# A change to a kernel

A Trainium2 kernel in raw Bass. Each change is traced through the code before it is run; then its result is given, and at the end why.

## The inputs

From the reference program:

~~~python
D_MODEL = 1024
BATCH = 1
SEQ = 2048
DEPTH = 1
DEC_BATCH = 1
DEC_SEQ = 32
PAST_LEN = 2048
CHUNK = 64
CONV_DIM = D_MODEL // 2
CONV_W = 3
N_HEADS = 8
HEAD_DIM = 64
ATT_DIM = N_HEADS * HEAD_DIM
QBLOCK = 128
FORGET_BIAS = 2.0
LN_EPS = 1e-5
ALPHA = (2.0 * DEPTH) ** 0.25
BETA = (8.0 * DEPTH) ** -0.25
IN_COLS = 4 * CONV_DIM + 3 * ATT_DIM + N_HEADS + ATT_DIM + 2 * D_MODEL
kernel_name = "hybrid_shortconv_fox_stream_step"
_drawn_inputs = setup_inputs
def setup_inputs(seed: int = 0) -> dict:
    key = jax.random.key(seed)
    ks = jax.random.split(key, 18)
    n = jax.random.normal
    f32 = jnp.float32
    return {
        "x_prompt": n(ks[0], (BATCH, SEQ, D_MODEL), f32),
        "x_sample": n(ks[1], (DEC_BATCH, DEC_SEQ, D_MODEL), f32),
        "cache_k": n(ks[2], (DEPTH, DEC_BATCH, PAST_LEN, N_HEADS, HEAD_DIM), f32),
        "cache_v": n(ks[3], (DEPTH, DEC_BATCH, PAST_LEN, N_HEADS, HEAD_DIM), f32),
        "cache_logf": jax.nn.log_sigmoid(FORGET_BIAS + n(ks[4], (DEPTH, DEC_BATCH, PAST_LEN, N_HEADS), f32)),
        "state_conv": n(ks[5], (DEPTH, DEC_BATCH, CONV_W - 1, CONV_DIM), f32),
        "ln_in_g": 1.0 + 0.02 * n(ks[6], (D_MODEL,), f32),
        "ln_in_b": 0.02 * n(ks[7], (D_MODEL,), f32),
        "w_in": n(ks[8], (DEPTH, D_MODEL, IN_COLS), f32) * D_MODEL ** -0.5,
        "b_f": FORGET_BIAS + 0.1 * n(ks[9], (DEPTH, N_HEADS), f32),
        "conv_w": n(ks[10], (DEPTH, CONV_W, CONV_DIM), f32) * CONV_W ** -0.5,
        "w_proj_a": n(ks[11], (DEPTH, CONV_DIM, D_MODEL), f32) * (CONV_DIM ** -0.5 * BETA),
        "w_proj_b": n(ks[12], (DEPTH, ATT_DIM, D_MODEL), f32) * (ATT_DIM ** -0.5 * BETA),
        "w_out": n(ks[13], (DEPTH, D_MODEL, D_MODEL), f32) * (D_MODEL ** -0.5 * BETA),
        "ln_g": 1.0 + 0.02 * n(ks[14], (DEPTH, D_MODEL), f32),
        "ln_b": 0.02 * n(ks[15], (DEPTH, D_MODEL), f32),
    }
def setup_inputs(seed=0):
    import zlib
    import numpy as np
    out = dict(_drawn_inputs(seed))
    spreads = {}
    factors = {'cache_k': 6.839,
     'cache_v': 5.028,
     'cache_logf': 8.0,
     'state_conv': 4.178,
     'ln_g': 2.875,
     'ln_b': 2.865}
    for name, (base, spread) in spreads.items():
        noise = np.random.default_rng([zlib.crc32(name.encode()), seed]).standard_normal(out[name].shape)
        drawn = base * np.exp(spread * noise) if base else spread * noise
        out[name] = __import__('jax').numpy.asarray(drawn.astype(out[name].dtype))
    for name, factor in factors.items():
        out[name] = (out[name] * factor).astype(out[name].dtype)
    return out
~~~

## The kernel

This version passes the check below. Parts that the changes do not touch are left out, as marked.

~~~python
from contextlib import ExitStack
import concourse.bass as bass
from concourse import mybir
F32 = mybir.dt.float32
F32R = mybir.dt.float32r
BF16 = mybir.dt.bfloat16
ALU = mybir.AluOpType
ACT = mybir.ActivationFunctionType
AX_X = mybir.AxisListType.X
P = 128
D = 1024
KT = D // P
SEQ = 2048
DEC = 32
PAST = 2048
T = SEQ + DEC
CH = 416
NCH = T // CH
SUB = CH // 4
TAIL = SEQ - (NCH - 1) * CH
H = 8
HD = 64
ATT = H * HD
CONV = 512
CW = 3
NB = SEQ // P
QW = 512
NQ = SEQ // QW
# ... lines 29 to 36 left out
HK = KT // 2
# ... lines 38 to 50 left out
def build(nc, x_prompt, x_sample, cache_k, cache_v, cache_logf, state_conv, ln_in, w_tiles, w_f, b_f,
# ... lines 52 to 60 left out
        return nc.dram_tensor(name, shape, F32, kind="Internal").ap()
# ... lines 62 to 64 left out
        vh=dram("v_hi", (T, ATT)), vl=dram("v_lo", (T, ATT)),
# ... lines 66 to 71 left out
    g_out = [nc.alloc_semaphore(name=f"g_out{i}") for i in range(2)]
    lead = lead_tensors(nc)
# ... lines 74 to 79 left out
def tools(nc, ctx, held, tag):
    def sb(name, shape, dt=F32):
        return ctx.enter_context(nc.sbuf_tensor(f"{tag}_{name}", shape, dt))
    def pb(name, shape=(P, 512), dt=F32):
        return ctx.enter_context(nc.psum_tensor(f"{tag}_{name}", list(shape), dt))
    def sem(name):
        held.append(nc.alloc_semaphore(name=f"{tag}_{name}"))
        return held[-1]
# ... lines 88 to 92 left out
    def __call__(self, name, shape, at, dt=F32):
# ... lines 94 to 97 left out
    sb, me = Place(nc, "at"), Stage()
    me.main = sb("main", [P, 2, 4, SEQ], 0, F32R)
    me.km = [sb(f"km{i}", [HD + 4, SEQ], (20480, 43072)[i], F32R) for i in range(2)]
    me.qm = [sb(f"qm{i}", [HD + 4, SEQ], (22528, 45120)[i], F32R) for i in range(2)]
    me.max_in1, me.main_in, me.v_in, me.rows_in = (
        nc.alloc_semaphore(name=f"at_{x}") for x in ("max_in1", "lead_main_in", "lead_v_in", "lead_rows_in"))
# ... lines 104 to 139 left out
        for what, before in (("k", 2), ("v", 1)):
# ... lines 141 to 157 left out
def front(nc, held, s, g_out, lead, x_prompt, x_sample, ln_in, w_tiles, w_f, b_f, conv_w, cache_logf, state_conv, ident, causal,
          k_prompt, v_prompt, logf_prompt, conv_prompt, k_sample, v_sample, logf_sample, conv_sample):
    with ExitStack() as ctx:
        _, pb, sem = tools(nc, ctx, held, "fr")
        sb = Place(nc, "fr")
# ... lines 163 to 192 left out
        v0 = [lead.main[:, 0, 2 + x].rearrange("p (b c) -> p b c", c=P) for x in range(2)]
# ... lines 194 to 235 left out
        lead_in, lead_ones, lead_consts = sem("lead_in"), sem("lead_ones"), sem("lead_consts")
# ... lines 237 to 287 left out
        def _(sp):
            def load_x(n):
                at = GT * (n // NBLK) + P * (n % NBLK)
                rows, q = norm_rows(n), x_in[n % NBLK]
                if n >= NBLK:
                    before = n - NBLK if n < NBLK + 3 else n - 3
# ... lines 294 to 338 left out
            def rows_out(i, what, to, to_sample):
                sp.wait_ge(t_read, uses[what, i, 1] + 1)
# ... lines 341 to 348 left out
            def v_split_out(i, n):
# ... lines 350 to 353 left out
                for to, of in (("vh", oh), ("vl", ol)):
                    src = of[:, n % 2, :].bitcast(F32).rearrange("p (a c) -> p a c", a=NBLK)
# ... lines 356 to 359 left out
            def load_lead():
                sp.wait_ge(x_lo, NPRO * NG)
                sp.wait_ge(ol_done, 4 * 9 + 2)
                for to, of in ((km0, s["kh"]), (qm0, s["qh"])):
                    sp.dma_start(to[0:HD, :].bitcast(F32), of[0:HD, 0:SEQ]).then_inc(lead_in, 16)
                sp.wait_ge(ck_out, 32 * NG)
                sp.wait_ge(lead_ones, 2)
                sp.dma_start(km0[HD:HD + 2, :].bitcast(F32), s["ck"][:, 0:1, 0:SEQ].rearrange("a h t -> a (h t)"))\
                  .then_inc(lead_in, 16)
                sp.wait_ge(lr_out, 32 * NG + 16)
                sp.dma_start(mask[:, :], causal).then_inc(lead_in, 16)
            def load_lead_main(n):
# ... lines 372 to 384 stand in the diff
                    sp.dma_start(qm0[HD + 2 + i:HD + 3 + i, :].bitcast(F32).rearrange("a (t q) -> a t q", q=P),
                                 neg_rows[i * NB:(i + 1) * NB, :]).then_inc(lead.rows_in, 16)
            def load_lead_next():
                sp.wait_ge(lead_ones, 7)
                rows = slice(HD, 2 * HD)
                for to, of in ((km1[0:HD, :], s["kh"][rows, 0:SEQ]), (qm1[0:HD, :], s["qh"][rows, 0:SEQ]),
                               (km1[HD:HD + 2, :], s["ck"][:, 1:2, 0:SEQ].rearrange("a h t -> a (h t)"))):
                    sp.dma_start(to.bitcast(F32), of).then_inc(lead.max_in1, 16)
# ... lines 393 to 410 left out
            for i in range(NSETS + 2):
# ... lines 412 to 467 left out
                if i % PER == 4 and i < NSETS:
                    sp.wait_ge(flo_done, g + 1)
                    n = GT if g < NG - 1 else LAST_PROMPT
                    for x, of in enumerate((fz, fe)):
                        sp.dma_start(s["ck"][x, :, g * GT:g * GT + n], of[:, 0:n]).then_inc(ck_out, 16)
# ... lines 473 to 485 left out
                if n is not None:
# ... lines 487 to 489 left out
                if i == 2 * PER + 14:
                    sp.wait_ge(past_lo, 2)
                    for x, of in enumerate(past_h):
                        at = SEQ + x * PAST // 2
                        sp.dma_start(s["ck"][0, :, at:at + PAST // 2], of[:, :]).then_inc(ck_out, 16)
                    sp.dma_start(s["ck"][1, :, SEQ:SEQ + PAST], past_c[:, :]).then_inc(ck_out, 16)
                    for x, of in enumerate((fz, fe)):
                        sp.dma_start(s["ck"][x, :, SEQ + PAST:CKW], of[:, LAST_PROMPT:LAST_VALID]).then_inc(ck_out, 16)
                if i == 2 * PER + 10:
                    load_lead()
# ... lines 500 to 506 stand in the diff
                sp.wait_ge(h_out[b], 16 * NG)
            sp.wait_ge(oh_out[0], 64 * 4 * NG)
# ... lines 509 to 515 left out
        def _(pe):
            def product(i, idx):
# ... lines 518 to 535 left out
                for k in range(HK):
                    first = idx in (0, 1, 4, 5) and k == 0
# ... lines 538 to 571 left out
            def forget(g):
# ... lines 573 to 578 left out
                for c, parts in enumerate((((0, 0), (2, HK)), ((3, 0), (6, HK)))):
                    for n, (slot, at) in enumerate(parts):
                        for k in range(HK):
                            first = n == 0 and k == 0
# ... lines 583 to 909 left out
        def _(dve):
# ... lines 911 to 1059 left out
            for i in range(NSETS + 2):
# ... lines 1061 to 1199 left out
                if i == 2 * PER + 11:
                    dve.wait_ge(past_sum, 4)
                    tail = slice(LAST_PROMPT, LAST_VALID)
                    dve.tensor_tensor_scan(fcum[:, tail], ones[:, 0:1].broadcast_to([H, DEC]), flf[:, tail], past_c[:, PAST - 1:PAST],
                                           ALU.mult, ALU.add).then_inc(summed, 1)
                if i == 2 * PER + 13:
                    dve.wait_ge(summed, NG + 1)
                    for half in range(2):
                        dve.wait_ge(past_hi, half + 1)
                        at = slice(half * PAST // 2, (half + 1) * PAST // 2)
                        dve.scalar_tensor_tensor(out=past_c[:, at].bitcast(F32R), in0=past_c[:, at], scalar=-8.0,
                                                 in1=past_h[half][:, :], op0=ALU.mult, op1=ALU.subtract)
                    dve.wait_ge(fhi_done, NG + 1)
                    tail = slice(LAST_PROMPT, LAST_VALID)
                    dve.scalar_tensor_tensor(out=fe[:, tail].bitcast(F32R), in0=fcum[:, tail], scalar=-8.0, in1=fz[:, tail],
                                             op0=ALU.mult, op1=ALU.subtract).then_inc(past_lo, 2)
        @block.gpsimd
        def _(pool):
# ... lines 1218 to 1226 left out
            pool.wait_ge(x_lo, NPRO * NG)
            for t in (km0, qm0):
                pool.memset(t[HD:HD + 4, :].bitcast(F32), 1.0).then_inc(lead_ones, 1)
# ... lines 1230 to 1239 stand in the diff
            pool.memset(km1[HD:HD + 4, :].bitcast(F32), 1.0).then_inc(lead_ones, 1)
            for idx in (0, 2, 5):
                pool.wait_ge(w_lo[idx], NSETS)
            pool.memset(qm1[HD:HD + 4, :].bitcast(F32), 1.0).then_inc(lead_ones, 1)
def project(pe, out, parts):
    for i, (w_hi, w_lo, x_hi, x_lo) in enumerate(parts):
        pe.matmul(out, w_hi, x_hi, start=(i == 0), stop=False)
        pe.matmul(out, w_hi, x_lo, start=False, stop=False)
        last = pe.matmul(out, w_lo, x_hi, start=False, stop=(i == len(parts) - 1))
    return last
def rest(nc, held, s, g_out, lead, cache_k, cache_v, causal, blocks, wpa_tiles, wpb_tiles, w_out, ln_in, ln_out, y_prompt, y_sample):
    with ExitStack() as ctx:
        att = prompt_attention(nc, held, s, g_out, lead, causal)
        sam = sample_attention(nc, held, s, att, cache_k, cache_v, blocks)
        mrg = merge(nc, held, s, g_out, att, sam, wpa_tiles, wpb_tiles)
# ... lines 1255 to 1283 left out
def prompt_attention(nc, held, s, g_out, lead, causal):
    st_ = Stage()
    with ExitStack() as ctx:
        _, pb, sem = tools(nc, ctx, held, "at")
        sb = Place(nc, "at")
        HR = HD + 4
        main = lead.main
        km = lead.km + [sb("km2", [HR, SEQ], 16384, F32R)]
        qm = lead.qm + [sb("qm2", [HR, SEQ], 26624, F32R)]
        RING = 4
        wide_mask = sb("wide_mask", [P, QW], 28672)
        p_hi = sb("p_hi", [P, RING, QW], 30720, F32R)
        p_lo = sb("p_lo", [P, RING, QW], 32768, F32R)
        zb = sb("zb", [HD, 2, SEQ], 34880)
        y = sb("y", [HD + 1, 2, SEQ], 38976)
        rcp_all = sb("rcp_all", [HD, SEQ], 18432)
        y_hi = sb("y_hi", [HD, NQ, QW], 24576, F32R)
        y_lo = sb("y_lo", [HD, NQ, QW], 47168, F32R)
        mask = sb("mask", [P, P], 49344)
        eye, eye_b, mask_b = lead.eye, lead.eye_b, lead.mask_b
        piece_max, row_max, neg_max, neg_rows = lead.piece_max, lead.row_max, lead.neg_max, lead.neg_rows
# ... lines 1305 to 1311 stand in the diff
        const_in, ones_set = sem("const_in"), sem("ones_set")
        main_in = [sem(f"main_in{i}") for i in range(2)]
        max_in = [sem("max_in0"), lead.max_in1, sem("max_in2")]
        m_in = [sem(f"m_in{i}") for i in range(3)]
        s_done = sem("s_done")
        p_done = sem("p_done")
        lo_done = sem("lo_done")
        pv_done = sem("pv_done")
        unit_done = sem("unit_done")
# ... lines 1321 to 1327 stand in the diff
        y_scaled = sem("y_scaled")
        y_gated, yh_done, yl_done = sem("y_gated"), sem("yh_done"), sem("yl_done")
        y_out = [sem(f"y_out{i}") for i in range(NQ)]
        steps = [(q, kb) for q in range(NQ) for kb in range(4 * q + 4)]
        NS = len(steps)
        ends = [steps.index((q, 4 * q + 3)) for q in range(NQ)]
        units = [(i, c) for i in range(NB) for c in range(i // 4 + 1)]
        NU = len(units)
# ... lines 1336 to 1345 stand in the diff
        st_.rows_done = rows_done
        st_.all_p, st_.all_pv, st_.all_read = (lo_done, NS * H + RING), (pv_done, NS * H + RING), (o_read, NQ * H + 2)
        st_.head6_done = pv_done, NS * (H - 1) + RING
        st_.scaled, st_.gated = (y_scaled, NQ * H), (y_gated, NQ * H)
        st_.highs, st_.lows = (yh_done, NQ * H), (yl_done, NQ * H)
        st_.head6_lows = yl_done, NQ * (H - 1)
# ... lines 1352 to 1357 left out
        def y_store(sp, h, q):
            sp.wait_ge(yl_done, NQ * h + q + 1)
            for to, of in ((s["ybh"], y_hi), (s["ybl"], y_lo)):
# ... lines 1361 to 1378 stand in the diff
            def load_max(h):
                rows, m = slice(h * HD, (h + 1) * HD), h % 3
                for to, of in ((km[m][0:HD], s["kh"][rows, 0:SEQ]), (qm[m][0:HD], s["qh"][rows, 0:SEQ]),
                               (km[m][HD:HD + 2], s["ck"][:, h:h + 1, 0:SEQ].rearrange("a h t -> a (h t)"))):
                    sp.dma_start(to.bitcast(F32), of).then_inc(max_in[m], 16)
            def load_main(h):
                rows, b = slice(h * HD, (h + 1) * HD), h % 2
# ... lines 1386 to 1406 stand in the diff
                        sp.wait_ge(ones_set, 2)
                    load_max(h + 2)
                if h == 1:
# ... lines 1410 to 1427 stand in the diff
                d = max(0, kb - 4 * q)
                keys, cols = slice(kb * P, (kb + 1) * P), slice(d * P, QW)
                asked = slice(q * QW + d * P, (q + 1) * QW)
                if st == 0:
                    if h == 0:
                        pe.wait_ge(lead.main_in, 64)
                        pe.wait_ge(lead.rows_in, 32)
# ... lines 1435 to 1441 stand in the diff
                diagonal = kb >= 4 * q
                pe.matmul(bank[:, cols], ks[:, b, keys], qs[:, b, asked], start=True, stop=False)
                last = pe.matmul(bank[:, cols], km[h % 3][:, keys], qm[h % 3][:, asked], start=False, stop=not diagonal)
                if diagonal:
                    last = pe.matmul(bank[:, d * P:(d + 1) * P], eye_b[:, :], mask_b[:, :], start=False, stop=True)
                last.then_inc(s_done, 1)
            def values(h, b, st):
                q, kb = steps[st]
# ... lines 1450 to 1465 stand in the diff
                width = end - c * QW
                if u == 0:
                    pe.wait_ge(max_in[h % 3], 48 * (h // 3 + (1 if h % 3 else 0)))
# ... lines 1469 to 1473 left out
                pe.matmul(bank[:, 0:width], qm[h % 3][0:HD + 2, i * P:(i + 1) * P], km[h % 3][0:HD + 2, c * QW:end],
# ... lines 1475 to 1478 left out
            def head(h, b, more=True, ahead=True):
                for st in range(NS):
                    if st + LEAD < NS:
                        scores(h, b, st + LEAD)
                    elif ahead:
                        scores(h + 1, 1 - b, st + LEAD - NS)
                    if more:
                        for u in step_units(st):
                            unit(h + 1, 1 - b, u, m_bank[u % 2])
# ... lines 1488 to 1498 stand in the diff
                act.wait_ge(y_out[q], 32 * h)
            act.activation(y_hi[:, q, :], y[0:HD, b, q * QW:(q + 1) * QW], ACT.Copy).then_inc(yh_done, 1)
        st_.upper = upper
        def scalar(act):
            act.sem_inc(lo_done, RING)
            act.sem_inc(pv_done, RING)
            act.sem_inc(unit_read, 2)
            act.sem_inc(o_read, 2)
            def probs(h, st):
                q, kb = steps[st]
                cols = slice(max(0, kb - 4 * q) * P, QW)
# ... lines 1510 to 1517 stand in the diff
                    act.wait_ge(m_in[(h - 1) % 3], used(h - 1, 3, 32))
                act.activation(neg_rows[:, :], m_bank[0][0:2 * NB, 0:P], ACT.Copy).then_inc(rows_done, 1)
            for h in range(H):
                for st in range(NS):
# ... lines 1522 to 1534 stand in the diff
                q, kb = steps[st]
                cols = slice(max(0, kb - 4 * q) * P, QW)
                r = st % RING
                dve.wait_ge(p_done, NS * h + st + 1)
                dve.tensor_tensor(p_lo[:, r, cols], s_bank[r][:, cols], p_hi[:, r, cols].bitcast(F32), ALU.subtract)\
                   .then_inc(lo_done, 1)
            def unit(h, u, bank):
                i, c = units[u]
                width = min((c + 1) * QW, (i + 1) * P) - c * QW
# ... lines 1544 to 1547 left out
                else:
                    dve.tensor_tensor_reduce(out=bank[:, 0:width], in0=bank[:, 0:width], in1=wide_mask[:, QW - width:QW],
                                             scale=1.0, scalar=-3e38, op0=ALU.add, op1=ALU.max,
                                             accum_out=piece_max[:, i, c:c + 1]).then_inc(unit_read, 1)
            def whole_max(h):
# ... lines 1553 to 1557 left out
                dve.tensor_scalar(neg_max[:, 0:NB], row_max[:, :], -1.0, None, ALU.mult).then_inc(maxed, 1)
                dve.wait_ge(maxed, 2 * h)
                dve.scalar_tensor_tensor(out=neg_max[:, NB:2 * NB], in0=row_max[:, :], scalar=-1.0,
# ... lines 1561 to 1570 stand in the diff
                        low(h, st + 1)
                    elif more or not b:
                        low(h + 1, 0)
                    if more:
                        for u in step_units(st):
# ... lines 1576 to 1589 stand in the diff
            dve.wait_ge(mask_made, 2)
            low(0, 0)
            for h in range(H):
                if h == 1:
# ... lines 1594 to 1602 stand in the diff
        def gate(pool, h, b, q):
            pool.wait_ge(y_scaled, NQ * h + q + 1)
            at = y[0:HD, b, q * QW:(q + 1) * QW]
            pool.tensor_tensor(at, at, zb[:, b, q * QW:(q + 1) * QW], ALU.mult).then_inc(y_gated, 1)
        def lower(pool, h, b, q):
            pool.wait_ge(yh_done, NQ * h + q + 1)
            pool.tensor_tensor(y_lo[:, q, :], y[0:HD, b, q * QW:(q + 1) * QW], y_hi[:, q, :].bitcast(F32),
                               ALU.subtract).then_inc(yl_done, 1)
        st_.scale, st_.gate, st_.lower = scale, gate, lower
        def gpsimd(pool, sam):
# ... lines 1613 to 1629 stand in the diff
    me = Stage()
    with ExitStack() as ctx:
        _, pb, sem = tools(nc, ctx, held, "sa")
        sb = Place(nc, "sa")
# ... lines 1634 to 1636 left out
        HQ = H * DEC
# ... lines 1638 to 1642 left out
        ND = NB // 2
        k_rows = sb("k_rows", [P, NP, 4, ATT], 0)
        v_rows = sb("v_rows", [P, ND, 2, ATT], 0)
        v_hi = sb("v_hi", [P, NB, ATT], 8192, F32R)
# ... lines 1647 to 1649 left out
        p_hi = sb("p_hi", [P, 2, 2 * HQ], 18432, F32R)
        p_lo = sb("p_lo", [P, 2, 2 * HQ], 19456, F32R)
# ... lines 1652 to 1657 left out
        v_lo = sb("v_lo", [P, NB, ATT], 34880, F32R)
# ... lines 1659 to 1668 left out
        row_max, shift, sums, rcp = (small[:, 10 + 2 * i:12 + 2 * i] for i in range(4))
        last_t = [pb(f"t{i}") for i in (2, 3)]
        s_bank = [pb(f"s{i}") for i in range(2)]
        o_bank = [pb(f"o{i}") for i in range(2)]
# ... lines 1673 to 1677 left out
        v_in = [sem(f"v_in{i}") for i in range(ND)]
# ... lines 1679 to 1683 left out
        p_turned, ph_done, pl_done, pv_done, summed, rcp_done = (
            sem("p_turned"), sem("ph"), sem("pl"), sem("pv"), sem("summed"), sem("rcp"))
        rows_done, y_turned, y_done, yh_done, yl_done = (
            sem("rows"), sem("y_turned"), sem("y"), sem("yh"), sem("yl"))
# ... lines 1688 to 1754 left out
        def scalar(act, mrg):
# ... lines 1756 to 1765 left out
            def upper(n):
                rows, cols = turned_part(n)
                act.wait_ge(p_turned, n + 1)
                if n >= 2:
                    act.wait_ge(pv_done, n - 1)
                act.activation(p_hi[0:rows, n % 2, 0:cols], t_bank[n % 4][0:rows, 0:cols], ACT.Copy)\
                   .then_inc(ph_done, 1)
# ... lines 1773 to 1814 left out
            act.activation(y_hi[:, :, :], y[:, :, :], ACT.Copy).then_inc(yh_done, 1)
        def vector(dve, mrg):
# ... lines 1817 to 1822 left out
            def lower(n):
                rows, cols = turned_part(n)
                dve.wait_ge(ph_done, n + 1)
                dve.tensor_tensor(p_lo[0:rows, n % 2, 0:cols], t_bank[n % 4][0:rows, 0:cols],
                                  p_hi[0:rows, n % 2, 0:cols].bitcast(F32), ALU.subtract).then_inc(pl_done, 1)
            dve.wait_ge(pick_in, 16)
            dve.tensor_copy(pick[:, :], pick32[:, :]).then_inc(picked, 1)
            for c in range(NP):
                for t in range(4 * c, 4 * c + 4):
                    dve.wait_ge(k_hi_done, t + 1)
                    at = slice((t % 4) * P, (t % 4 + 1) * P)
# ... lines 1834 to 1840 stand in the diff
            low_v(dve, 4, v_lo_own)
            max_scores(NP - 1)
            max_scores(NP)
# ... lines 1844 to 1846 left out
            dve.tensor_scalar(shift, row_max, -SCALE, None, ALU.mult).then_inc(shifted, 1)
            low_v(dve, 5, v_lo_own)
            for n in range(NT):
                lower(n)
                if n == 1:
                    dve.wait_ge(*att.gated)
                    low_v(dve, 2, v_lo_own)
                    low_v(dve, 3, v_lo_own)
                if n in (4, 5):
                    dve.wait_ge(*att.lows)
# ... lines 1857 to 1859 left out
                if n >= NT - 3 and n < NT - 1:
                    g = n - (NT - 3)
                    dve.wait_ge(exped, 2 * NP + 2)
                    dve.tensor_reduce(sums[:, g:g + 1], probs[:, g, :], AX_X, ALU.add).then_inc(summed, 1)
            mrg.low_w(dve, 0, 1)
            dve.wait_ge(summed, 2)
            dve.reciprocal(rcp, sums).then_inc(rcp_done, 1)
            dve.wait_ge(rcp_done, 1)
            dve.wait_ge(pv_done, NT)
# ... lines 1869 to 1875 left out
            for i in range(2):
                rows = slice(i * HD, (i + 1) * HD)
                for a in range(2):
                    own = slice((2 * a + i) * DEC, (2 * a + i + 1) * DEC)
                    o = s_bank[0][rows, :].rearrange("p (g a c) -> p g a c", g=2, a=2)[:, :, a, own]
                    pair = y[rows, :, :].rearrange("p (g a) q -> p g a q", a=2)[:, :, a, :]
                    gate = zb[rows, :, :].rearrange("p (g a) q -> p g a q", a=2)[:, :, a, :]
# ... lines 1883 to 1886 left out
        def tensor(pe, mrg):
            def scores(c):
# ... lines 1889 to 1893 left out
                for g in range(2):
# ... lines 1895 to 1899 left out
                    for a in (2 * g, 2 * g + 1):
                        own = slice(a * HQ + g * P, a * HQ + (g + 1) * P)
# ... lines 1902 to 1919 left out
            def values(n):
# ... lines 1921 to 1928 left out
                for kb in range(2 * n, min(2 * n + 2, NK)):
                    for g in range(2):
                        own = slice((kb % 2) * HQ + g * P, (kb % 2) * HQ + (g + 1) * P)
# ... lines 1932 to 1974 left out
def merge(nc, held, s, g_out, att, sam, wpa_tiles, wpb_tiles):
    me = Stage()
    with ExitStack() as ctx:
        _, pb, sem = tools(nc, ctx, held, "mg")
        sb = Place(nc, "mg")
# ... lines 1980 to 1990 left out
        part = sb("part", [P, 2, 2, CH], 42368)
# ... lines 1992 to 1999 left out
        gated, added = sem("gated"), sem("added")
        NT = D // P // 4
        IT = 4 * NCH
        items = [(n, b) for n in range(NCH) for b in range(4)]
# ... lines 2004 to 2007 left out
        me.gated, me.added = gated, added
# ... lines 2009 to 2020 left out
        def load_gates(sp, t, n, b):
# ... lines 2022 to 2024 left out
            own = slice((4 * t + b) * P, (4 * t + b + 1) * P)
# ... lines 2026 to 2036 left out
        me.load_w, me.load_y, me.load_gates, me.step, me.items, me.names = load_w, load_y, load_gates, step, items, names
# ... lines 2038 to 2109 left out
def output_norm(nc, held, s, mrg, w_out, ln_in, ln_out, y_prompt, y_sample):
    me = Stage()
    with ExitStack() as ctx:
        _, pb, sem = tools(nc, ctx, held, "ln")
        sb = Place(nc, "ln")
# ... lines 2115 to 2210 left out
        def tensor(pe):
            pe.wait_ge(w_lo_done, KT)
            for t in range(N):
# ... lines 2214 to 2219 left out
                for half in range(2):
                    cols = slice(half * 512, (half + 1) * 512)
# ... lines 2222 to 2244 left out
        def vector(dve):
# ... lines 2246 to 2260 left out
            def norm(t, pieces):
# ... lines 2262 to 2270 left out
                dve.scalar_tensor_tensor(out=y[b][r], in0=y[b][r], scalar=rstd[r, b:b + 1], in1=shift[r, :],
                                         op0=ALU.mult, op1=ALU.add).then_inc(y_done, 1)
# ... lines 2273 to 2277 left out
            for of in (in_gain, in_shift):
                dve.tensor_scalar(of[:, :], of[:, :], ALPHA, None, ALU.mult).then_inc(in_scaled, 1)
# ... lines 2280 to 2300 left out
        me.tensor, me.scalar, me.vector, me.gpsimd = tensor, scalar, vector, gpsimd
    return me
def tail_loads(sp, s, att, sam, mrg, out):
# ... lines 2304 to 2314 stand in the diff
    mrg.load_gates(sp, 0, 0, 1)
    mrg.load_y(sp, 0, "yah")
    sam.load_new_v(sp)
# ... lines 2318 to 2320 left out
    for q in range(NQ):
        att.y_store(sp, h, q)
    for q in att.y_out:
# ... lines 2324 to 2401 left out
~~~

## The check

Each version is built for the chip and then run in the instruction-level simulator with its race detector on. The run must end, and the outputs must be finite and agree with the reference within bounds. A version can fail by a data race, a semaphore race, a deadlock, NaN or inf, wrong values, a read of memory that it has not written, or a refusal by the build. The simulator fills memory that was never written with NaN and refuses most reads of bytes that still belong to an earlier tile. The race detector takes semaphore waits and drains, with what follows from them, as order. Queue order serves between TensorE's matmuls and transposes, except in the row-tile case below; on another engine it does not order a compute instruction's write after an earlier compute instruction's read, whatever the distance. It also counts as data races, when nothing orders them, two engines on one PSUM bank and 32-partition quadrant, reads included; two matmuls from different row tiles of one tiling mode into one bank and quadrant; and two Pool instructions in which different Q7 cores both read or both write the same 16 partitions, the cores being counted from each operand's start partition. A wait on an engine's compute instruction covers its earlier compute instructions. Most reads of SBUF or PSUM bytes last written under another tensor's name are refused, padding included.

## Change 1, to the kernel above

~~~diff
--- before.py
+++ after.py
@@ -372,13 +372,14 @@
                 sp.wait_ge(*ck_all)
                 to, of = ((ks0[0:HD], s["kh"]), (qs0[0:HD], s["ql"]), (ks0[HD:P], s["kl"]), (qs0[HD:P], s["qh"]))[n]
                 sp.dma_start(to.bitcast(F32), of[0:HD, 0:SEQ]).then_inc(lead.main_in, 16)
-            def load_lead_v(x, of):
-                sp.dma_start(v0[x][:, :, 0:HD].bitcast(F32), of[0:SEQ, 0:HD].rearrange("(b p) c -> p b c", p=P))\
-                  .then_inc(lead.v_in, 16)
+            def load_lead_v(to, first, last, of):
+                sp.dma_start(to.bitcast(F32), of[0:SEQ, first:last].rearrange("(b p) c -> p b c", p=P),
+                             allow_slow_non_contiguous=(last == first + 1)).then_inc(lead.v_in, 16)
             def load_lead_low():
                 for idx in (0, 2, 5):
                     sp.wait_ge(w_lo[idx], NSETS - 1)
-                load_lead_v(1, s["vl"])
+                load_lead_v(v0[0][:, :, HD + 1:P], 1, HD, s["vl"])
+                load_lead_v(v0[1][:, :, 0:1], 0, 1, s["vl"])
             def load_lead_rows():
                 sp.wait_ge(rows_done, 1)
                 for i in range(2):
@@ -500,7 +501,7 @@
                 if 2 * PER + 15 <= i < 2 * PER + 19:
                     load_lead_main(i - 2 * PER - 15)
                 if i == 2 * PER + 19:
-                    load_lead_v(0, s["vh"])
+                    load_lead_v(v0[0][:, :, 0:HD], 0, HD, s["vh"])
                 if i == NSETS - 1:
                     load_lead_low()
             for b in range(NBLK):
@@ -1230,10 +1231,10 @@
             pool.wait_ge(lead_ones, 2)
             pool.memset(piece_max[:, :, :], -3e38).then_inc(lead_ones, 1)
             pool.wait_ge(*ck_all)
-            pool.memset(v0[0][:, :, HD:P].bitcast(F32), 1.0).then_inc(lead_ones, 1)
+            pool.memset(v0[0][:, :, HD:HD + 1].bitcast(F32), 1.0).then_inc(lead_ones, 1)
             for idx in (0, 2, 5):
                 pool.wait_ge(w_lo[idx], NSETS - 1)
-            pool.memset(v0[1][:, :, HD:P].bitcast(F32), 0.0).then_inc(lead_ones, 1)
+            pool.memset(v0[1][:, :, 1:P].bitcast(F32), 0.0).then_inc(lead_ones, 1)
             pool.wait_ge(lead_ones, 5)
             pool.wait_ge(oh_out[0], 64 * 4 * NG)
             pool.wait_ge(oh_out[1], 96 * 4 * NG)
@@ -1305,7 +1306,12 @@
         sums = sb("sums", [P, NB], 49840)
         rcp = sb("rcp", [P, NB], 49856)
         ks, qs = main[:, :, 0], main[:, :, 1]
-        v_hi, v_lo = (main[:, :, 2 + x].rearrange("p a (b c) -> p a b c", c=P) for x in range(2))
+        v_both, v_first = (main[:, :, 2 + x].rearrange("p a (b c) -> p a b c", c=P) for x in range(2))
+        first_row = sb("first_row", [P, P], 29184, F32R)
+        acc = sb("acc", [P, QW], 29312, F32R)
+        lanes = sb("lanes", [HD, 1], 29824)
+        part = sb("part", [HD, QW], 29832)
+        term = sb("term", [P, QW], 30344)
         s_bank = [pb(f"s{i}") for i in range(RING)]
         o_bank = [pb(f"o{i}") for i in range(2)]
         m_bank = [pb(f"m{i}") for i in range(2)]
@@ -1321,7 +1327,8 @@
         unit_read = sem("unit_read")
         mask_turned, mask_made = sem("mask_turned"), sem("mask_made")
         maxed, split, turned, rows_done = sem("maxed"), sem("split"), sem("turned"), sem("rows_done")
-        o_read = sem("o_read")
+        o_read, part_done, closed, acc_scaled, acc_done, first_row_set, lanes_set = (
+            sem(x) for x in ("o_read", "part_done", "closed", "acc_scaled", "acc_done", "first_row_set", "lanes_set"))
         sum_out, sums_in, rcp_done, rcp_out, rcp_in = (
             sem("sum_out"), sem("sums_in"), sem("rcp_done"), sem("rcp_out"), sem("rcp_in"))
         zb_in = [sem(f"zb_in{i}") for i in range(2)]
@@ -1336,10 +1343,25 @@
         LEAD = 3
         def step_units(st):
             return range(min(NU, st * 4 // 3), min(NU, (st + 1) * 4 // 3))
-        INVERT = 9
-        FINISH = {20 + 4 * q + x + x // 2: (q, x) for x in range(3) for q in range(NQ)}
-        FINISH_LOW = {st + 5: q for st, (q, x) in FINISH.items() if x == 0}
+        INVERT = {15: (0, 0), 23: (0, 1), 35: (0, 2), 12: (1, 3)}
+        SCALE_AT = {24: (0, 0), 0: (1, 1), 2: (1, 2), 18: (1, 3)}
+        GATE_AT = {25: (0, 0), 1: (1, 1), 3: (1, 2), 19: (1, 3)}
+        UPPER_AT = {28: (0, 0), 4: (1, 1), 6: (1, 2), 22: (1, 3)}
+        LOWER_AT = {29: (0, 0), 5: (1, 1), 7: (1, 2), 23: (1, 3)}
+        PART_AT = {(e + 5) % NS: (0 if e + 5 < NS else 1, q) for q, e in enumerate(ends)}
+        TAKE_AT = {(e + 4) % NS: (0 if e + 4 < NS else 1, q) for q, e in enumerate(ends)}
         TURN = 32
+        def pooled(st):
+            q, kb = steps[st]
+            return kb < 4 * q and kb % 2 == 1
+        def pooled_through(h, st):
+            return sum(map(pooled, range(NS))) * h + sum(map(pooled, range(st + 1)))
+        def added_through(h, q):
+            return pooled_through(h, ends[q]) - 3 * h - q
+        def at_step(plan, h, st):
+            back, q = plan.get(st, (0, None))
+            h -= back
+            return (h, q) if q is not None and h >= 0 else None
         def used(h, slots, per):
             return per * (h // slots + (1 if h % slots else 0))
         st_.eye, st_.mask, st_.eye_b = eye, mask, eye_b
@@ -1361,18 +1383,23 @@
                 sp.dma_start(to[h * HD:(h + 1) * HD, q * QW:(q + 1) * QW], of[:, q, :].bitcast(F32))\
                   .then_inc(y_out[q], 16)
         def sum_store(sp, h, q):
-            sp.wait_ge(o_read, NQ * h + q + 3)
-            sp.dma_start(s["sums"][h:h + 1, q * QW:(q + 1) * QW], y[HD:HD + 1, h % 2, q * QW:(q + 1) * QW])\
+            sp.wait_ge(part_done, NQ * h + q + 1)
+            sp.dma_start(s["sums"][h:h + 1, q * QW:(q + 1) * QW], part[0:1, :])\
               .then_inc(sum_out, 16)
-        def sums_load(sp, h):
-            sp.wait_ge(sum_out, 64 * h + 64)
-            sp.dma_start(sums[:, :], s["sums"][h:h + 1, :].rearrange("a (p b) -> (a p) b", p=P)).then_inc(sums_in, 16)
-        def rcp_store(sp, h):
-            sp.wait_ge(rcp_done, h + 1)
-            sp.dma_start(s["rcps"][h:h + 1, :].rearrange("a (p b) -> (a p) b", p=P), rcp[:, :]).then_inc(rcp_out, 16)
-        def rcp_load(sp, h):
-            sp.wait_ge(rcp_out, 16 * h + 16)
-            sp.dma_start(rcp_all[:, :], s["rcps"][h:h + 1, :].broadcast_to([HD, SEQ])).then_inc(rcp_in, 16)
+        def sums_load(sp, h, q):
+            sp.wait_ge(sum_out, 16 * (NQ * h + q) + 16)
+            sp.dma_start(sums[:, 4 * q:4 * q + 4], s["sums"][h:h + 1, q * QW:(q + 1) * QW].rearrange("a (p b) -> (a p) b", p=P))\
+              .then_inc(sums_in, 16)
+        def rcp_store(sp, h, q):
+            sp.wait_ge(rcp_done, NQ * h + q + 1)
+            sp.dma_start(s["rcps"][h:h + 1, q * QW:(q + 1) * QW].rearrange("a (p b) -> (a p) b", p=P), rcp[:, 4 * q:4 * q + 4])\
+              .then_inc(rcp_out, 16)
+        def rcp_load(sp, h, q):
+            sp.wait_ge(rcp_out, 16 * (NQ * h + q) + 16)
+            if h:
+                sp.wait_ge(y_scaled, NQ * (h - 1) + q + 1)
+            sp.dma_start(rcp_all[:, q * QW:(q + 1) * QW], s["rcps"][h:h + 1, q * QW:(q + 1) * QW].broadcast_to([HD, QW]))\
+              .then_inc(rcp_in, 16)
         st_.y_store, st_.sum_store, st_.sums_load, st_.rcp_store, st_.rcp_load = (
             y_store, sum_store, sums_load, rcp_store, rcp_load)
         def sync(sp, sam):
@@ -1386,21 +1413,20 @@
                 for to, of in ((ks[0:HD, b], s["kh"][rows, 0:SEQ]), (qs[0:HD, b], s["ql"][rows, 0:SEQ]),
                                (ks[HD:P, b], s["kl"][rows, 0:SEQ]), (qs[HD:P, b], s["qh"][rows, 0:SEQ])):
                     sp.dma_start(to.bitcast(F32), of).then_inc(main_in[b], 16)
-                for to, of in ((v_hi, s["vh"]), (v_lo, s["vl"])):
-                    sp.dma_start(to[:, b, :, 0:HD].bitcast(F32), of[0:SEQ, rows].rearrange("(b p) c -> p b c", p=P))\
-                      .then_inc(main_in[b], 16)
+                for to, of in ((v_both[:, b, :, 0:HD], s["vh"][0:SEQ, rows]),
+                               (v_both[:, b, :, HD + 1:P], s["vl"][0:SEQ, h * HD + 1:(h + 1) * HD]),
+                               (v_first[:, b, :, 0:1], s["vl"][0:SEQ, h * HD:h * HD + 1])):
+                    sp.dma_start(to.bitcast(F32), of.rearrange("(b p) c -> p b c", p=P),
+                                 allow_slow_non_contiguous=(of.shape[1] == 1)).then_inc(main_in[b], 16)
             for h in range(H):
                 if h == 0:
                     sp.dma_start(mask[:, :], causal).then_inc(const_in, 16)
-                if h:
-                    sum_store(sp, h - 1, 3)
-                    sums_load(sp, h - 1)
-                    rcp_store(sp, h - 1)
-                    rcp_load(sp, h - 1)
+                if h > 1:
+                    sp.wait_ge(y_gated, NQ * (h - 1))
                 sp.dma_start(zb[:, h % 2], s["zb"][h * HD:(h + 1) * HD, 0:SEQ]).then_inc(zb_in[h % 2], 16)
                 if h + 1 < H:
                     if h:
-                        sp.wait_ge(pv_done, NS * h + RING)
+                        sp.wait_ge(closed, 3 * h)
                     load_main(h + 1)
                 if h + 2 < H:
                     if h == 0:
@@ -1410,18 +1436,32 @@
                     sam.early_loads(sp)
                 if h == H - 1:
                     sam.key_loads(sp)
+                if h:
+                    sum_store(sp, h - 1, 3)
+                    y_store(sp, h - 1, 1)
+                    y_store(sp, h - 1, 2)
+                    sums_load(sp, h - 1, 3)
                 sum_store(sp, h, 0)
+                sums_load(sp, h, 0)
+                if h:
+                    rcp_store(sp, h - 1, 3)
+                    rcp_load(sp, h - 1, 3)
+                rcp_store(sp, h, 0)
                 sum_store(sp, h, 1)
+                rcp_load(sp, h, 0)
+                sums_load(sp, h, 1)
                 if h:
-                    y_store(sp, h - 1, 0)
+                    y_store(sp, h - 1, 3)
+                rcp_store(sp, h, 1)
+                rcp_load(sp, h, 1)
                 sum_store(sp, h, 2)
-                if h:
-                    y_store(sp, h - 1, 1)
+                if h < H - 1:
+                    y_store(sp, h, 0)
+                sums_load(sp, h, 2)
                 if h + 1 < H:
                     max_rows(sp, h + 1)
-                if h:
-                    y_store(sp, h - 1, 2)
-                    y_store(sp, h - 1, 3)
+                rcp_store(sp, h, 2)
+                rcp_load(sp, h, 2)
         def tensor(pe):
             def scores(h, b, st):
                 q, kb = steps[st]
@@ -1435,7 +1475,7 @@
                     if h == 1:
                         pe.wait_ge(ones_set, 4)
                     if h:
-                        pe.wait_ge(main_in[b], used(h, 2, 96))
+                        pe.wait_ge(main_in[b], used(h, 2, 112))
                         pe.wait_ge(m_in[h % 3], used(h, 3, 32))
                 pe.wait_ge(lo_done, NS * h + st + 1)
                 bank = s_bank[st % RING]
@@ -1450,16 +1490,22 @@
                 d = max(0, kb - 4 * q)
                 cols = slice(d * P, QW)
                 if h == 0 and st == 0:
-                    pe.wait_ge(lead.v_in, 32)
+                    pe.wait_ge(lead.v_in, 48)
                 if kb == 0:
                     pe.wait_ge(o_read, NQ * h + q + 1)
                 pe.wait_ge(lo_done, NS * h + st + 1 + RING)
                 r = st % RING
                 o = o_bank[q % 2][:, cols]
-                pe.matmul(o, v_hi[:, b, kb, :], p_hi[:, r, cols], start=(kb == 0), stop=False)
-                pe.matmul(o, v_hi[:, b, kb, :], p_lo[:, r, cols], start=False, stop=False)
-                pe.matmul(o, v_lo[:, b, kb, :], p_hi[:, r, cols], start=False, stop=(kb == 4 * q + 3))\
-                  .then_inc(pv_done, 1)
+                pe.matmul(o, v_both[:, b, kb, :], p_hi[:, r, cols], start=(kb == 0), stop=False)
+                last = pe.matmul(o, v_both[:, b, kb, :], p_lo[:, r, cols], start=False, stop=False)
+                if not pooled(st):
+                    last = pe.matmul(o, v_first[:, b, kb, :], p_hi[:, r, cols], start=False, stop=(q == 0 and kb == 3))
+                last.then_inc(pv_done, 1)
+            def close(h, q):
+                if h == 0 and q == 1:
+                    pe.wait_ge(first_row_set, 2)
+                pe.wait_ge(acc_done, added_through(h, q))
+                pe.matmul(o_bank[q % 2][:, :], first_row[:, :], acc[:, :], start=False, stop=True).then_inc(closed, 1)
             def unit(h, b, u, bank):
                 i, c = units[u]
                 end = min((c + 1) * QW, (i + 1) * P)
@@ -1488,11 +1534,16 @@
                         if st == TURN:
                             turn(h + 1)
                     values(h, b, st)
+                    if h and st == 0:
+                        close(h - 1, NQ - 1)
+                    if st - 1 in ends[1:-1]:
+                        close(h, ends.index(st - 1))
             pe.matmul(m_bank[1][:, 0:P], mask_b[:, :], eye_b[:, :], start=True, stop=True).then_inc(mask_turned, 1)
             for st in range(LEAD):
                 scores(0, 0, st)
             for h in range(H):
                 head(h, h % 2, h < H - 1, h < H - 1)
+            close(H - 1, NQ - 1)
         def upper(act, h, b, q):
             act.wait_ge(y_gated, NQ * h + q + 1)
             if h:
@@ -1510,8 +1561,20 @@
                 r = st % RING
                 act.wait_ge(s_done, NS * h + st + 1)
                 act.wait_ge(pv_done, NS * h + st + 1)
+                before = (h, st - RING) if st >= RING else (h - 1, st - RING + NS)
+                if before[0] >= 0 and pooled(before[1]):
+                    act.wait_ge(acc_scaled, pooled_through(*before))
                 act.activation(p_hi[:, r, cols], s_bank[r][:, cols], ACT.Exp, scale=SCALE)
                 act.activation(s_bank[r][:, cols], s_bank[r][:, cols], ACT.Exp, scale=SCALE).then_inc(p_done, 1)
+            def copy_part(h, q):
+                n = NQ * h + q
+                if q:
+                    act.wait_ge(closed, 3 * h + q)
+                else:
+                    act.wait_ge(pv_done, NS * h + ends[q] + 1 + RING)
+                act.wait_ge(o_read, n + 2)
+                act.wait_ge(sum_out, 16 * n)
+                act.activation(part[:, :], o_bank[q % 2][HD:2 * HD, :], ACT.Copy).then_inc(part_done, 1)
             def copy_rows(h):
                 act.wait_ge(turned, h)
                 if h > 1:
@@ -1522,13 +1585,17 @@
                     probs(h, st)
                     if h < H - 1 and st == TURN + 1:
                         copy_rows(h + 1)
-                    if st in FINISH and FINISH[st][1] == 2 and h:
-                        upper(act, h - 1, 1 - h % 2, FINISH[st][0])
-        def invert(dve, h):
-            dve.wait_ge(sums_in, 16 * h + 16)
+                    if at_step(PART_AT, h, st):
+                        copy_part(*at_step(PART_AT, h, st))
+                    job = at_step(UPPER_AT, h, st)
+                    if job and job[0] < H - 1:
+                        upper(act, job[0], job[0] % 2, job[1])
+            copy_part(H - 1, NQ - 1)
+        def invert(dve, h, q):
+            dve.wait_ge(sums_in, 16 * (NQ * h + q) + 16)
             if h:
-                dve.wait_ge(rcp_out, 16 * h)
-            dve.reciprocal(rcp[:, :], sums[:, :]).then_inc(rcp_done, 1)
+                dve.wait_ge(rcp_out, 16 * (NQ * (h - 1) + q) + 16)
+            dve.reciprocal(rcp[:, 4 * q:4 * q + 4], sums[:, 4 * q:4 * q + 4]).then_inc(rcp_done, 1)
         st_.invert = invert
         def vector(dve, sam):
             def low(h, st):
@@ -1561,10 +1628,12 @@
                                          in1=neg_max[:, 0:NB].bitcast(F32), op0=ALU.mult, op1=ALU.subtract)\
                    .then_inc(split, 1)
             def take(h, b, q):
-                dve.wait_ge(pv_done, NS * h + ends[q] + 1 + RING)
+                dve.wait_ge(part_done, NQ * h + q + 1)
                 if h > 1:
                     dve.wait_ge(yl_done, NQ * (h - 1))
-                dve.tensor_copy(y[:, b, q * QW:(q + 1) * QW], o_bank[q % 2][0:HD + 1, :]).then_inc(o_read, 1)
+                o = o_bank[q % 2]
+                dve.scalar_tensor_tensor(out=y[0:HD, b, q * QW:(q + 1) * QW], in0=part[:, :], scalar=lanes[:, :],
+                                         in1=o[0:HD, :], op0=ALU.mult, op1=ALU.add).then_inc(o_read, 1)
             def head(h, b, more=True):
                 for st in range(NS):
                     if st + 1 < NS:
@@ -1576,14 +1645,15 @@
                             unit(h + 1, u, m_bank[u % 2])
                         if st == TURN - 2:
                             whole_max(h + 1)
-                    if st - 2 in ends[:-1]:
-                        take(h, b, ends.index(st - 2))
-                    if b and st == 1:
-                        take(h - 1, 1 - b, NQ - 1)
-                    if st == INVERT and h:
-                        invert(dve, h - 1)
-                if b:
-                    take(h, b, NQ - 1)
+                    job = at_step(TAKE_AT, h, st)
+                    if job:
+                        take(job[0], job[0] % 2, job[1])
+                    if at_step(INVERT, h, st):
+                        invert(dve, *at_step(INVERT, h, st))
+            dve.memset(lanes[:, :], 1.0).then_inc(lanes_set, 1)
+            dve.wait_ge(lanes_set, 1)
+            dve.memset(lanes[0:1, :], 0.0).then_inc(lanes_set, 1)
+            dve.wait_ge(lanes_set, 2)
             dve.memset(wide_mask[:, 0:QW - P], 0.0).then_inc(mask_made, 1)
             dve.wait_ge(mask_turned, 1)
             dve.tensor_copy(wide_mask[:, QW - P:QW], m_bank[1][:, 0:P]).then_inc(mask_made, 1)
@@ -1594,9 +1664,10 @@
                     dve.wait_ge(const_in, 16)
                     sam.masks(dve)
                 head(h, h % 2, h < H - 1)
+            take(H - 1, (H - 1) % 2, NQ - 1)
         def scale(pool, h, b, q):
+            pool.wait_ge(rcp_in, 16 * (NQ * h + q) + 16)
             if q == 0:
-                pool.wait_ge(rcp_in, 16 * h + 16)
                 pool.wait_ge(zb_in[b], 16 * (h // 2 + 1))
             at = y[0:HD, b, q * QW:(q + 1) * QW]
             pool.tensor_tensor(at, at, rcp_all[:, q * QW:(q + 1) * QW], ALU.mult).then_inc(y_scaled, 1)
@@ -1613,17 +1684,41 @@
             for t in (km[2], qm[2]):
                 pool.memset(t[HD:HR, :].bitcast(F32), 1.0).then_inc(ones_set, 1)
             pool.wait_ge(ones_set, 2)
-            pool.memset(v_hi[:, 1, :, HD:P].bitcast(F32), 1.0).then_inc(ones_set, 1)
-            pool.memset(v_lo[:, 1, :, HD:P].bitcast(F32), 0.0).then_inc(ones_set, 1)
+            pool.memset(v_both[:, 1, :, HD:HD + 1].bitcast(F32), 1.0).then_inc(ones_set, 1)
+            pool.memset(v_first[:, 1, :, 1:P].bitcast(F32), 0.0).then_inc(ones_set, 1)
+            pool.memset(first_row[:, 1:P].bitcast(F32), 0.0).then_inc(first_row_set, 1)
+            pool.memset(first_row[:, 0:1].bitcast(F32), 1.0).then_inc(first_row_set, 1)
             for q in g_out:
                 pool.wait_ge(q, 32 * 4 * NG)
             sam.clear_queries(pool)
-            for h in range(1, H):
+            def first_channel(h, st):
+                q, kb = steps[st]
+                r, n = st % RING, pooled_through(h, st)
+                own = v_first[:, h % 2, kb, 0:1].bitcast(F32)
+                pool.wait_ge(p_done, NS * h + st + 1)
+                if kb == 1:
+                    if h == 0 and q == 1:
+                        pool.wait_ge(lead.v_in, 48)
+                    if h and q == 1:
+                        pool.wait_ge(main_in[h % 2], used(h, 2, 112))
+                    if n > 1:
+                        pool.wait_ge(closed, 3 * h + q - 1)
+                    pool.tensor_scalar(acc[:, :], p_hi[:, r, :].bitcast(F32), own, None, ALU.mult).then_inc(acc_scaled, 1)
+                else:
+                    added = n - 3 * h - q
+                    if added > 1:
+                        pool.wait_ge(acc_done, added - 1)
+                    pool.tensor_scalar(term[:, :], p_hi[:, r, :].bitcast(F32), own, None, ALU.mult).then_inc(acc_scaled, 1)
+                    pool.wait_ge(acc_scaled, n)
+                    pool.tensor_tensor(acc[:, :], acc[:, :].bitcast(F32), term[:, :], ALU.add).then_inc(acc_done, 1)
+            for h in range(H):
                 for st in range(NS):
-                    if st in FINISH_LOW:
-                        lower(pool, h - 1, 1 - h % 2, FINISH_LOW[st])
-                    if st in FINISH and FINISH[st][1] < 2:
-                        (scale, gate)[FINISH[st][1]](pool, h - 1, 1 - h % 2, FINISH[st][0])
+                    if pooled(st):
+                        first_channel(h, st)
+                    for plan, what in ((LOWER_AT, lower), (SCALE_AT, scale), (GATE_AT, gate)):
+                        job = at_step(plan, h, st)
+                        if job and job[0] < H - 1:
+                            what(pool, job[0], job[0] % 2, job[1])
         st_.sync, st_.tensor, st_.scalar, st_.vector, st_.gpsimd = sync, tensor, scalar, vector, gpsimd
     return st_
 def sample_attention(nc, held, s, att, cache_k, cache_v, blocks):
@@ -1834,7 +1929,7 @@
                     dve.tensor_tensor(kT[c % 2][1][:, :, at], four(t), kT[c % 2][0][:, :, at].bitcast(F32), ALU.subtract)\
                        .then_inc(k_lo_done, 1)
                 if c == 0:
-                    att.invert(dve, H - 1)
+                    att.invert(dve, H - 1, NQ - 1)
                 if c:
                     max_scores(c - 1)
             dve.wait_ge(*att.head6_lows)
@@ -2304,11 +2399,11 @@
     h = H - 1
     att.sum_store(sp, h, 3)
     sam.load_v(sp, 0)
-    att.sums_load(sp, h)
+    att.sums_load(sp, h, 3)
     sam.load_v(sp, 1)
-    att.rcp_store(sp, h)
+    att.rcp_store(sp, h, 3)
     sam.load_v(sp, 2)
-    att.rcp_load(sp, h)
+    att.rcp_load(sp, h, 3)
     sam.load_v(sp, 3)
     sp.wait_ge(sam.scored, 6)
     mrg.load_gates(sp, 0, 0, 0)
~~~

### Trace

1. The hunks, in order.
 - `load_lead_v` takes a destination and a column range. `load_lead_low` issues two loads, so there are three on `lead.v_in`.
 - At `i == 2 * PER + 19`, `v0[0][:, :, 0:HD]` gets `vh`.
 - The front memsets shrink to column 64 of `v0[0]` and columns 1..127 of `v0[1]`.
 - New SBUF names are `first_row`, `acc`, `lanes`, `part` and `term`. `v_hi`/`v_lo` become `v_both`/`v_first`.
 - New semaphores are `part_done`, `closed`, `acc_scaled`, `acc_done`, `first_row_set` and `lanes_set`.
 - The step plans `INVERT` to `TAKE_AT` and the helpers `pooled`, `pooled_through`, `added_through` are new.
 - Sums and reciprocals move per quarter: `sum_store`, `sums_load`, `rcp_store`, `rcp_load`.
 - `sync` is reordered, and `load_main` issues seven DMAs.
 - PE: `values` drops the third product on pooled steps, and `close` is added.
 - ACT: `copy_part` and a wait on `acc_scaled` are added. DVE: `take` combines halves, and `invert` is per quarter.
 - Pool: `first_channel` is added. The tail passes quarter 3.

2. Algebra of the new value layout. `v_both` holds v_hi in columns 0..63, ones in 64 and v_lo channels 1..63 in 65..127; `v_first` holds channel 0 in column 0 and zeros elsewhere. Row 64 of the bank is the sum, and rows 65..127 are the low parts. `take` computes `part*lanes + o[0:HD]` with `lanes[0]=0`, so the sum is not added into channel 0. `first_row` has ones in column 0 only, so `close` adds the key sum of `acc` to row 0. The algebra closes.

3. Counts. `ends` is 3, 11, 23, 39 and NS is 40. `pooled` is true for 2, 4 and 6 steps at q=1,2,3, so 12 per head and 9 adds per head. `added_through(0,1)=2-0-1=1`, `added_through(0,2)=6-2=4`, `added_through(0,3)=12-3=9`. `acc_done` rises once per step with kb over 1, giving 1, 3, 5 for the quarters, cumulatively 1, 4, 9. These agree.

4. `closed`: `if st - 1 in ends[1:-1]` places q=1 at st 12 and q=2 at st 24; q=3 comes at st 0 of the next head, so (h,q) is number 3h+q. `copy_part` waits on that number, and `load_main(h+1)` on `closed >= 3h`, which covers PE values of head h-1 and, through `acc_done`, Pool's reads of `v_first`. `main_in` gets 7*16=112 per load, matching `used(h, 2, 112)`. This closes.

5. Banks: PE opens (h,q) after `o_read >= 4h+q+1`. The counter starts at 2, so takes through two quarters back are done, and each take follows its `part_done`. ACT and DVE do not read the bank together. `part` is reused after `o_read >= n+2` and `sum_out >= 16n`. This closes.

6. Is there room for the new buffers? `Place` offsets count 4-byte words: `main` has 2*4*2048=16384 words at 0 and `km2` stands at 16384; 2048 more gives `rcp_all` at 18432. `wide_mask` is 28672..29184. Then `first_row` 29184..29312, `acc` 29312..29824, `lanes` 29824, `part` 29832..30344, `term` 30344..30856. But `p_hi = sb("p_hi", [P, RING, QW], 30720, F32R)` is not moved. `term` [P, 512] needs 512 words, and only 376 lie before 30720. Its last 136 words are the first 136 columns of `p_hi` slot 0, on all 128 partitions.

7. Are the two live at the same time? First write of `term`: h=0, q=1, kb=3, st=7, slot 3. Pool waits `p_done >= 8`, then writes all 512 columns of `term`, hitting `p_hi[:, 0, 0:136]`. Slot 0 there belongs to st 4 and next to st 8.
 PE read of st 4: ACT's st 7 waited `pv_done >= 8`, which with the initial RING of 4 means values through st 3 only. Nothing orders `values(h, b, 4)` before Pool's write.
 ACT write of st 8: `probs(0, 8)` waits `s_done`, `pv_done >= 9`, and an `acc_scaled` wait only if `pooled(4)`. Step 4 is q=1, kb=0, not pooled, so there is no wait on Pool. ACT writes columns 0..511 of slot 0 (kb=4, d=0) while Pool may write `term`. The two engines write the same bytes unordered.

8. Could `acc_scaled` or another wait order this indirectly? `probs(0, 9)` waits for the pooled step 5, and `probs(0, 11)` for step 7. Both come after `probs(0, 8)` in ACT's queue. Pool waits for nothing from PE's step 4 before writing `term`; `closed` is waited only for n over 1 at kb 1. So no printed wait closes it. `Place` itself is left out; a refusal of overlaps there cannot be seen, and the file reuses offsets between stages freely.

9. Consequence at the same place: Pool then reads `term` through `tensor_tensor`, whose last columns may hold exponentials, and PE's slot 0 may hold `term`. Wrong values or a refused read under another name would follow, but the unordered accesses are already there.

10. Remaining: shared DMA semaphores. `rcp_load(0, 0)` and `rcp_load(0, 1)` both increment `rcp_in`. `scale(0,0)` stands at Pool st 24 and waits for 16; SP issues the second load after `invert` at DVE st 23 and after its own wait on `rcp_out`, with no direct wait on `rcp_in`. The Trainium skill's DMA page says that DMAs of one issuing engine do not complete in FIFO order. `sums_load(h-1,3)` and `sums_load(h,0)` pair on `sums_in`, and there either increment could meet the wait in `invert`. These come later than st 7.

11. Operand legality: `tensor_scalar` on Pool uses SBUF operands only, with a [P,1] scalar; `copy_part` moves partitions 64..127 to 0..63 on ACT, both aligned starts. `lanes` is set with waits before use. Nothing is refused on the printed lines.

12. Weighing: the overlap of `term` with `p_hi` slot 0 is met at st 7 of head 0 and is unordered against both ACT and PE, whatever the schedule. The semaphore sharing comes later. A refused read of the shared bytes is the nearest rival. The forecast is a data race in SBUF.

Verdict before the run: it fails with a data race (chance of passing: 4 in 100).

### Result

The version failed with a data race.

~~~text
RaceCondition: Single-core race (core 0)
WRITE(at_term_14214) without proper synchronization with prior op READ(at_p_hi_14200) which is PE instruction #6566, but this WRITE is only synchronized with PE instructions through #6562.
Prior Instruction I-15191 :  PE Matmult out=[dt.float32@at_o1_set:[[512, 128], [1, 512]]] in=[dt.float32r@at_p_hi_14200_set:[[2048, 128], [1, 512]], dt.float32r@at_main_49_set+6144:[[16384, 128], [1, 128]]] start_tensor_calc=False stop_tensor_calc=False tile_size=(128, 128) tile_position=(0, 0)  update:S[at_pv_done]++1
Current Instruction I-24523 :  PL TensorScalarPtr wait:S[at_p_done]>=8 out=[dt.float32@at_term_14214_set:[[512, 128], [1, 512]]] in=[dt.float32@at_p_hi_14200_set+1536:[[2048, 128], [1, 512]], dt.float32@at_main_49_set+6528:[[16384, 128], [1, 1]]] op0=AluOpType.mult reverse0=False op1=AluOpType.bypass reverse1=False apply_transpose=False is_tensor_scalar_addr=False is_scalar_tensor_tensor=False is_tensor_tensor_scan=False negate_second_output=False  update:S[at_acc_scaled]++1
~~~

## Trying a fix

Steps 6 and 7 found this: at_term_14214 runs 136 words into at_p_hi_14200 slot 0, which PE #6566 still reads, while TensorScalarPtr is ordered only through #6562. A half-width term, filled and added twice, fits before 30720. Step 10's shared sums_in and rcp_in are mended too.

~~~diff
--- before.py
+++ after.py
@@ -1312,5 +1312,5 @@
         lanes = sb("lanes", [HD, 1], 29824)
         part = sb("part", [HD, QW], 29832)
-        term = sb("term", [P, QW], 30344)
+        term = sb("term", [P, QW // 2], 30344)
         s_bank = [pb(f"s{i}") for i in range(RING)]
         o_bank = [pb(f"o{i}") for i in range(2)]
@@ -1389,4 +1389,5 @@
         def sums_load(sp, h, q):
             sp.wait_ge(sum_out, 16 * (NQ * h + q) + 16)
+            sp.wait_ge(sums_in, 16 * (NQ * h + q))
             sp.dma_start(sums[:, 4 * q:4 * q + 4], s["sums"][h:h + 1, q * QW:(q + 1) * QW].rearrange("a (p b) -> (a p) b", p=P))\
               .then_inc(sums_in, 16)
@@ -1397,4 +1398,5 @@
         def rcp_load(sp, h, q):
             sp.wait_ge(rcp_out, 16 * (NQ * h + q) + 16)
+            sp.wait_ge(rcp_in, 16 * (NQ * h + q))
             if h:
                 sp.wait_ge(y_scaled, NQ * (h - 1) + q + 1)
@@ -1505,5 +1507,5 @@
                 if h == 0 and q == 1:
                     pe.wait_ge(first_row_set, 2)
-                pe.wait_ge(acc_done, added_through(h, q))
+                pe.wait_ge(acc_done, 2 * added_through(h, q))
                 pe.matmul(o_bank[q % 2][:, :], first_row[:, :], acc[:, :], start=False, stop=True).then_inc(closed, 1)
             def unit(h, b, u, bank):
@@ -1564,5 +1566,5 @@
                 before = (h, st - RING) if st >= RING else (h - 1, st - RING + NS)
                 if before[0] >= 0 and pooled(before[1]):
-                    act.wait_ge(acc_scaled, pooled_through(*before))
+                    act.wait_ge(acc_scaled, 2 * pooled_through(*before))
                 act.activation(p_hi[:, r, cols], s_bank[r][:, cols], ACT.Exp, scale=SCALE)
                 act.activation(s_bank[r][:, cols], s_bank[r][:, cols], ACT.Exp, scale=SCALE).then_inc(p_done, 1)
@@ -1704,12 +1706,15 @@
                     if n > 1:
                         pool.wait_ge(closed, 3 * h + q - 1)
-                    pool.tensor_scalar(acc[:, :], p_hi[:, r, :].bitcast(F32), own, None, ALU.mult).then_inc(acc_scaled, 1)
+                    pool.tensor_scalar(acc[:, :], p_hi[:, r, :].bitcast(F32), own, None, ALU.mult).then_inc(acc_scaled, 2)
                 else:
                     added = n - 3 * h - q
-                    if added > 1:
-                        pool.wait_ge(acc_done, added - 1)
-                    pool.tensor_scalar(term[:, :], p_hi[:, r, :].bitcast(F32), own, None, ALU.mult).then_inc(acc_scaled, 1)
-                    pool.wait_ge(acc_scaled, n)
-                    pool.tensor_tensor(acc[:, :], acc[:, :].bitcast(F32), term[:, :], ALU.add).then_inc(acc_done, 1)
+                    for x in range(2):
+                        at = slice(x * QW // 2, (x + 1) * QW // 2)
+                        if added > 1 or x:
+                            pool.wait_ge(acc_done, 2 * (added - 1) + x)
+                        pool.tensor_scalar(term[:, :], p_hi[:, r, at].bitcast(F32), own, None, ALU.mult)\
+                            .then_inc(acc_scaled, 1)
+                        pool.wait_ge(acc_scaled, 2 * n - 1 + x)
+                        pool.tensor_tensor(acc[:, at], acc[:, at].bitcast(F32), term[:, :], ALU.add).then_inc(acc_done, 1)
             for h in range(H):
                 for st in range(NS):
~~~

term now ends at 30600, clear of p_hi. Both counters rise by two a step: acc_scaled ends at 192 and acc_done at 144, and the waits in close and probs are doubled. Each load on sums_in or rcp_in is now issued after the earlier ones have landed, so no increment can stand in for another. Left-out tensors between 29184 and 30720, and the reordered sync in later heads, remain the risks. Chance of passing: 60 in 100.

The patched version passed the check.

The pass confirms that the shared words were the fault: a `term` of 256 words ends at 30600, so the patch cures it. That `sums_in` and `rcp_in` needed their new waits is not proven; no run tested them alone, and the patched version was not run on a chip.

"Both counters rise by two a step" is false for `acc_done`, which does not rise at kb 1.

Given up: the second half's multiply waits for the first half's add, and SP holds back later transfers until earlier loads land.

## Why change 1 failed

The rule comes from the code's offsets and the check's race rule: when two tensors share bytes, a write through one must be ordered against every read or write of those bytes through the other, whatever their names.

Before the change these lines were protected because no printed tensor of this stage lay between `wide_mask` and `p_hi`. Each slot of `p_hi` was rewritten by ACT alone, after its wait on `pv_done`.

A chip would be harmed as well: the Trainium skill's architecture overview calls unsynchronised concurrent access to the same memory a real hazard. Here Pool can overwrite probabilities that PE has yet to read (not run).

The trace in hindsight. The forecast was right. Steps 6 and 7 decided it: the overlap, and the very pair that the message names.

One detail of step 1 is false: only the memset of `v0[0]` shrinks. The memset of `v0[1]` grows, from columns 64..127 to columns 1..127. This does not bear on the fault.

Step 8 left open whether the unprinted `Place` refuses overlaps; the build went through, so it did not refuse this one. Step 7's second pair, the ACT write of st 8 against `term`, is not named by the message.

Step 10's second fault, one semaphore for loads that can be in flight together, was not shown by the failing run. The patched version rules it out by making each load wait for the earlier ones on that semaphore. Step 11 found no refusal, and the run got past the build.

To carry over. When a change adds hand-placed buffers, add each one's width to its offset and compare the end with the start of the next live buffer. If they overlap, check that each write to the shared bytes through either buffer is ordered against the reads and writes through the other, and that nothing reads bytes last written under the other's name.
